# A change to a kernel

A Trainium2 kernel in Tile for eight cores. Each change is traced through the code before it is run; then its result is given, and at the end why.

## The inputs

From the reference program:

~~~python
D_MODEL = 1024
BATCH = 1
SEQ = 256
DEPTH = 1
EPS = 1e-6
PLE_DIM = 256
ATTN_HEADS = 16
HEAD_DIM = 64
ATTN_WIDTH = ATTN_HEADS * HEAD_DIM
MOBA_BLOCK = 256
MOBA_TOPK = 3
Q_CHUNK = 32
SSM_INNER = 2 * D_MODEL
SSM_HEADDIM = 64
SSM_HEADS = SSM_INNER // SSM_HEADDIM
SSM_GROUPS = 4
SSM_STATE = 128
SSM_CONV = 4
SSM_CHUNK = 128
CONV_DIM = SSM_INNER + 2 * SSM_GROUPS * SSM_STATE
DT_MIN = 0.001
DT_MAX = 0.1
D_FF = -(-8 * D_MODEL // (3 * 256)) * 256
IN_SPLITS = (ATTN_WIDTH, ATTN_WIDTH, ATTN_WIDTH, SSM_INNER, CONV_DIM, SSM_HEADS, D_MODEL, D_MODEL)
IN_DIM = sum(IN_SPLITS)
IN_OFFSETS = tuple(np.cumsum(IN_SPLITS)[:-1].tolist())
kernel_name = "hybrid_moba_mamba2_gated_block"
_drawn_inputs = setup_float32
def setup_float32(seed: int = 0) -> dict:
    key = jax.random.key(0)
    ks = jax.random.split(key, 24)
    f32 = jnp.float32
    def normal(k, shape, scale):
        return jax.random.normal(k, shape, f32) * scale
    def gain(k, shape):
        return 1.0 + 0.02 * jax.random.normal(k, shape, f32)
    dt0 = jnp.exp(jax.random.uniform(ks[9], (DEPTH, SSM_HEADS), f32, math.log(DT_MIN), math.log(DT_MAX)))
    return {
        "x": normal(ks[0], (BATCH, SEQ, D_MODEL), 1.0),
        "p": normal(ks[1], (DEPTH, BATCH, SEQ, PLE_DIM), 1.0),
        "ln1_g": gain(ks[2], (DEPTH, D_MODEL)),
        "w_in": normal(ks[3], (DEPTH, D_MODEL, IN_DIM), D_MODEL ** -0.5),
        "q_norm_g": gain(ks[4], (DEPTH, HEAD_DIM)),
        "k_norm_g": gain(ks[5], (DEPTH, HEAD_DIM)),
        "w_o_attn": normal(ks[6], (DEPTH, ATTN_WIDTH, D_MODEL), ATTN_WIDTH ** -0.5),
        "conv_w": normal(ks[7], (DEPTH, SSM_CONV, CONV_DIM), SSM_CONV ** -0.5),
        "conv_b": normal(ks[8], (DEPTH, CONV_DIM), 0.02),
        "dt_bias": dt0 + jnp.log(-jnp.expm1(-dt0)),
        "a_log": jnp.log(jax.random.uniform(ks[10], (DEPTH, SSM_HEADS), f32, 1.0, 16.0)),
        "d_skip": gain(ks[11], (DEPTH, SSM_HEADS)),
        "ssm_norm_g": gain(ks[12], (DEPTH, SSM_INNER)),
        "w_o_ssm": normal(ks[13], (DEPTH, SSM_INNER, D_MODEL), SSM_INNER ** -0.5),
        "w_out": normal(ks[14], (DEPTH, D_MODEL, D_MODEL), D_MODEL ** -0.5),
        "ln2_g": gain(ks[15], (DEPTH, D_MODEL)),
        "w_gate_up": normal(ks[16], (DEPTH, D_MODEL, 2 * D_FF), D_MODEL ** -0.5),
        "w_down": normal(ks[17], (DEPTH, D_FF, D_MODEL), D_FF ** -0.5),
        "ln3_g": gain(ks[18], (DEPTH, D_MODEL)),
        "w_ple_gate": normal(ks[19], (DEPTH, D_MODEL, D_MODEL), D_MODEL ** -0.5),
        "w_ple_proj": normal(ks[20], (DEPTH, PLE_DIM, D_MODEL), PLE_DIM ** -0.5),
    }
def setup_float32(seed=0):
    import zlib
    import numpy as np
    out = dict(_drawn_inputs(seed))
    spreads = {}
    factors = {'ln1_g': 3.549,
     'q_norm_g': 8.0,
     'k_norm_g': 8.0,
     'conv_b': 4.29,
     'd_skip': 7.98,
     'ssm_norm_g': 6.063,
     'ln2_g': 4.598,
     'ln3_g': 8.0}
    for name, (base, spread) in spreads.items():
        noise = np.random.default_rng([zlib.crc32(name.encode()), seed]).standard_normal(out[name].shape)
        drawn = base * np.exp(spread * noise) if base else spread * noise
        out[name] = __import__('jax').numpy.asarray(drawn.astype(out[name].dtype))
    for name, factor in factors.items():
        out[name] = (out[name] * factor).astype(out[name].dtype)
    return out
def setup_inputs():
    return {k: jnp.asarray(v).astype(jnp.bfloat16) for k, v in setup_float32(0).items()}
~~~

## The kernel

This version passes the check below.

~~~python
import contextlib
import concourse.bass as bass
from concourse import mybir
BF = mybir.dt.bfloat16
FH = mybir.dt.float16
F32 = mybir.dt.float32
AF = mybir.ActivationFunctionType
OP = mybir.AluOpType
AX = mybir.AxisListType
NEG = -1.0e30
EPS = 1e-6
SH = ("core_a", "core_b", "hbm")
def input_shard_spec():
    return {
        "w_o_attn": (None, SH, None),
        "w_o_ssm": (None, SH, None),
        "w_down": (None, SH, None),
        "dt_bias": (None, SH),
        "a_log": (None, SH),
        "d_skip": (None, SH),
        "ssm_norm_g": (None, SH),
    }
def kernel(tc, ins, outs):
    nc = tc.nc
    G = [list(range(8))]
    out = outs[0][0]
    x = ins["x"][0]
    V, S, P, T = nc.vector, nc.scalar, nc.gpsimd, nc.tensor
    D = nc.sync
    pid = D.partition_id()
    with (
        tc.sbuf_pool(name="sb", bufs=1) as pool,
        tc.tile_pool(name="ps", bufs=8, space=bass.MemoryType.PSUM) as pp,
        contextlib.ExitStack() as stk,
    ):
        def sb(shape, dt, name):
            return pool.tile(shape, dt, name=name)
        nps = [0]
        def psum(shape, dt=F32):
            nps[0] += 1
            return pp.tile(shape, dt, name=f"p{nps[0]}", tag="b")
        def bc(ap, axis, n):
            a = ap.unsqueeze(axis)
            shp = list(a.shape)
            shp[axis] = n
            return a.to_broadcast(shp)
        def table(name):
            return S.preload_act_table_set(name)
        def after(later, earlier, kind=mybir.DependencyClass.NoSync):
            li = getattr(later, "ins", later)
            ei = getattr(earlier, "ins", earlier)
            tc.add_manual_dep(li, ei.name, mybir.DependencyInfo(kind, mybir.DependencyReason.DATA), reason="order")
        table("natural_log_exp_and_others")
        xt = sb([128, 2, 1024], BF, "xt")
        xv = x.rearrange("(c p) d -> p c d", p=128)
        for c in range(2):
            S.dma_start(out=xt[:, c, :], in_=xv[:, c, :])
        stg = sb([8, 128], BF, "stg")
        S.dma_start(out=stg[:], in_=ins["ln1_g"][0].rearrange("(a c) -> a c", c=128))
        wi = ins["w_in"][0].rearrange("(k p) n -> p k n", p=128)
        def loadw(name, off, n):
            t = sb([128, 8, n], BF, name)
            D.dma_start(out=t[:], in_=wi[:, :, bass.ds(off, n)])
            return t
        wdt = loadw("wdt", pid * 4 + 8192, 4)
        wx = loadw("wx", pid * 256 + 5120, 256)
        grp = pid // 2
        cst = sb([4, 4, 128], BF, "cst")
        cw = ins["conv_w"][0]
        D.dma_start(out=cst[:, 0:2, :].rearrange("k i c -> k (i c)"), in_=cw[:, bass.ds(pid * 256, 256)])
        D.dma_start(out=cst[:, 2:4, :], in_=cw[:, 2048:3072].rearrange("k (b c) -> k b c", b=2)[:, :, bass.ds(grp * 128, 128)])
        cbr = sb([1, 4, 128], BF, "cbr")
        cb = ins["conv_b"]
        D.dma_start(out=cbr[:, 0:2, :].rearrange("o a b -> o (a b)"), in_=cb[:, bass.ds(pid * 256, 256)])
        D.dma_start(out=cbr[:, 2:4, :], in_=cb[:, 2048:3072].rearrange("k (b c) -> k b c", b=2)[:, :, bass.ds(grp * 128, 128)])
        wB = loadw("wB", grp * 128 + 7168, 128)
        wC = loadw("wC", grp * 128 + 7680, 128)
        wz = loadw("wz", pid * 256 + 3072, 256)
        wq = loadw("wq", pid * 128, 128)
        wk = loadw("wk", pid * 128 + 1024, 128)
        wos = sb([128, 2, 1024], BF, "wos")
        D.dma_start(out=wos[:], in_=ins["w_o_ssm"][0].rearrange("(a p) n -> p a n", p=128))
        wv = loadw("wv", pid * 128 + 2048, 128)
        wg = loadw("wg", pid * 256 + 8224, 256)
        xrow = sb([32, 1024], BF, "xrow")
        D.dma_start(out=xrow[:], in_=x[bass.ds(pid * 32, 32), :])
        prow = sb([32, 256], BF, "prow")
        D.dma_start(out=prow[:], in_=ins["p"][0, 0][bass.ds(pid * 32, 32), :])
        woa = sb([128, 1024], BF, "woa")
        D.dma_start(out=woa[:], in_=ins["w_o_attn"][0])
        wout = sb([128, 8, 1024], BF, "wout")
        wov = ins["w_out"][0].rearrange("(k p) n -> p k n", p=128)
        for q in range(4):
            D.dma_start(out=wout[:, 2 * q:2 * q + 2, :], in_=wov[:, 2 * q:2 * q + 2, :])
        wgu = sb([128, 8, 2, 352], BF, "wgu")
        guv = ins["w_gate_up"][0].rearrange("(k p) (u n) -> p k u n", p=128, u=2)
        idf = sb([128, 128], F32, "idf")
        P.memset(idf[:], 1.0)
        P.affine_select(out=idf[:], in_=idf[:], compare_op=OP.is_equal, fill=0.0, base=0, pattern=[[-1, 128]], channel_multiplier=1)
        row = sb([1, 16], BF, "row")
        P.dma_start(out=row[:, 0:4], in_=ins["a_log"][:])
        P.dma_start(out=row[:, 4:8], in_=ins["dt_bias"][:])
        stq = sb([2, 128], BF, "stq")
        P.dma_start(out=stq[0:1, :].rearrange("o (j d) -> o j d", j=2), in_=bc(ins["q_norm_g"][:], 1, 2))
        P.dma_start(out=stq[1:2, :].rearrange("o (j d) -> o j d", j=2), in_=bc(ins["k_norm_g"][:], 1, 2))
        dcol = sb([4, 1], BF, "dcol")
        P.dma_start(out=dcol[:], in_=ins["d_skip"][0].unsqueeze(1))
        stg2 = sb([18, 128], BF, "stg2")
        P.dma_start(out=stg2[16:18, :], in_=ins["ssm_norm_g"][0].rearrange("(a c) -> a c", c=128))
        P.dma_start(out=stg2[0:8, :], in_=ins["ln2_g"][0].rearrange("(a c) -> a c", c=128))
        P.dma_start(out=stg2[8:16, :], in_=ins["ln3_g"][0].rearrange("(a c) -> a c", c=128))
        trih = sb([128, 128], FH, "trih")
        P.memset(trih[:], 1.0)
        P.affine_select(out=trih[:], in_=trih[:], compare_op=OP.is_ge, fill=0.0, base=0, pattern=[[1, 128]], channel_multiplier=-1)
        truh = sb([128, 128], FH, "truh")
        P.memset(truh[:], 1.0)
        P.affine_select(out=truh[:], in_=truh[:], compare_op=OP.is_gt, fill=0.0, base=0, pattern=[[-1, 128]], channel_multiplier=1)
        msQ = sb([128, 128], BF, "msQ")
        P.memset(msQ[:], 0.0)
        P.affine_select(out=msQ[:], in_=msQ[:], compare_op=OP.is_ge, fill=NEG, base=0, pattern=[[-1, 128]], channel_multiplier=1)
        sel = sb([4, 256], BF, "sel")
        P.memset(sel[:], 1.0)
        P.affine_select(out=sel[:], in_=sel[:], compare_op=OP.is_ge, fill=0.0, base=0, pattern=[[1, 256]], channel_multiplier=-64)
        P.affine_select(out=sel[:], in_=sel[:], compare_op=OP.is_ge, fill=0.0, base=63, pattern=[[-1, 256]], channel_multiplier=64)
        mhalf = sb([128, 1], F32, "mhalf")
        P.memset(mhalf[:], -0.5)
        ES = mybir.EngineType
        stk.enter_context(tc.manual_schedule(engines={ES.PE, ES.Activation, ES.DVE}))
        ones = sb([128, 512], BF, "ones")
        V.memset(ones[:], 1.0)
        eps = sb([128, 1], F32, "eps")
        V.memset(eps[:], EPS)
        half = sb([1, 256], BF, "half")
        V.memset(half[:], 0.5)
        raw = sb([128, 260], FH, "raw")
        V.memset(raw[:, 0:3], 0.0)
        blk = sb([128, 128], BF, "blk")
        V.memset(blk[:], 0.0)
        V.memset(blk[0:64, 0:64], 1.0)
        V.memset(blk[64:128, 64:128], 1.0)
        def warm(n):
            pw = psum([128, 512])
            for _ in range(n):
                T.matmul(pw[:], lhsT=ones[:, 0:128], rhs=ones[:], start=True, stop=True)
        def rsqrt(dst, src, n):
            S.activation(dst, src, AF.Ln, scale=1.0 / n, bias=eps[0:dst.shape[0], :])
            return S.activation(dst, dst, AF.Exp, scale=-0.5)
        warm(9)
        junk = sb([128, 2, 1024], BF, "junk")
        ssx = [sb([128, 2], F32, f"ssx{c}") for c in range(2)]
        rsx = [sb([128, 1], F32, f"rsx{c}") for c in range(2)]
        def sumsq(c):
            n = 576 if c == 0 else 384
            S.activation(junk[:, c, 0:n], xt[:, c, 0:n], AF.Square, accum_out=ssx[c][:, 0:1])
            V.scalar_tensor_tensor(junk[:, c, n:1024], xt[:, c, n:1024], 1.0, xt[:, c, n:1024], op0=OP.mult, op1=OP.mult, accum_out=ssx[c][:, 1:2])
        def rstd(c):
            V.tensor_tensor(rsx[c][:], ssx[c][:, 0:1], ssx[c][:, 1:2], op=OP.add)
            rsqrt(rsx[c][:], rsx[c][:], 1024)
        idb = sb([128, 128], BF, "idb")
        idh = sb([128, 128], FH, "idh")
        V.tensor_copy(idb[:], idf[:])
        V.tensor_copy(idh[:], idf[:])
        sumsq(0)
        rstd(0)
        prm = sb([128, 8], F32, "prm")
        sumsq(1)
        hT = sb([128, 8, 256], FH, "hT")
        dgr = [sb([128, 128], FH, f"dgr{c}") for c in range(2)]
        pts = []
        def xpose(c):
            for lo, hi in ((0, 4), (4, 5), (5, 8)):
                pt = psum([128, hi - lo, 128])
                pts.append(pt)
                for a in range(lo, hi):
                    T.matmul(pt[:, a - lo, :], lhsT=xt[:, c, 128 * a:128 * a + 128], rhs=dgr[c][:], start=True, stop=True)
        def hmul(c):
            t = slice(128 * c, 128 * c + 128)
            V.tensor_tensor(hT[:, 0:4, t], pts[3 * c][:], bc(prm[:, 0:4], 2, 128), op=OP.mult)
            V.tensor_scalar(hT[:, 4, t], pts[3 * c + 1][:, 0, :], prm[:, 4:5], None, op0=OP.mult)
            for a in range(5, 8):
                S.activation(hT[:, a, t], pts[3 * c + 2][:, a - 5, :], AF.Copy, scale=prm[:, a:a + 1])
        V.tensor_scalar(dgr[0][:], idh[:], rsx[0][:], None, op0=OP.mult)
        xpose(0)
        pst = psum([128, 8], BF)
        T.transpose(pst[:], stg[:], idb[0:8, 0:8])
        rstd(1)
        V.tensor_copy(prm[:], pst[:])
        S.activation(dgr[1][:], idh[:], AF.Copy, scale=rsx[1][:])
        hmul(0)
        xpose(1)
        hmul(1)
        warm(1)
        def projT(dst, w, c0, n=128, ks=range(8)):
            for k in ks:
                T.matmul(dst, lhsT=w[:, k, c0:c0 + n], rhs=hT[:, k, :], start=(k == 0), stop=(k == 7))
        pcw = psum([128, 26], BF)
        for i in range(4):
            T.transpose(pcw[:, 4 * i:4 * i + 4], cst[:, i, :], idb[0:4, 0:4])
        T.transpose(pcw[:, 16:18], stq[:], idb[0:2, 0:2])
        for i in range(4):
            T.transpose(pcw[:, 18 + 2 * i:19 + 2 * i], cbr[:, i, :], idb[0:1, 0:1])
        pdt = psum([128, 16])
        T.matmul(pdt[:, 8:16], lhsT=ones[0:1, 0:128], rhs=row[:, 0:8], start=True, stop=True)
        for c in range(2):
            for k in range(8):
                T.matmul(pdt[:, 4 * c:4 * c + 4], lhsT=hT[:, k, 128 * c:128 * c + 128], rhs=wdt[:, k, :], start=(k == 0), stop=False)
            T.matmul(pdt[:, 4 * c:4 * c + 4], lhsT=ones[0:1, 0:128], rhs=row[:, 4:8], start=False, stop=True)
        cwh = sb([128, 26], F32, "cwh")
        V.tensor_scalar(cwh[:, 0:16], pcw[:, 0:16], 0.5, None, op0=OP.mult)
        for i in range(18, 26, 2):
            V.tensor_scalar(cwh[:, i:i + 1], pcw[:, i:i + 1], 0.5, None, op0=OP.mult)
        gq = sb([128, 2], F32, "gq")
        V.tensor_scalar(gq[:, 0:1], pcw[:, 16:17], 0.125, None, op0=OP.mult)
        V.tensor_copy(gq[:, 1:2], pcw[:, 17:18])
        dgt = sb([128, 4, 128], FH, "dgt")
        def dtap(i, e):
            if e is V:
                V.tensor_scalar(dgt[:, i, :], idh[:], cwh[:, 12 + i:13 + i], None, op0=OP.mult)
            else:
                S.activation(dgt[:, i, :], idh[:], AF.Copy, scale=cwh[:, 12 + i:13 + i])
        dtap(0, S)
        dtap(1, S)
        dtap(2, V)
        dtr = sb([128, 16], F32, "dtr")
        V.tensor_copy(dtr[:], pdt[:])
        dtn = sb([128, 8], F32, "dtn")
        V.scalar_tensor_tensor(dtn[:], dtr[:, 0:8], -1.0, dtr[:, 0:8], op0=OP.mult, op1=OP.min)
        eA = sb([128, 4], F32, "eA")
        S.activation(eA[:], dtr[:, 8:12], AF.Exp)
        S.activation(dtn[:], dtn[:], AF.Exp)
        S.activation(dtn[:], dtn[:], AF.Ln, bias=1.0)
        dtap(3, V)
        dts = sb([128, 8], F32, "dts")
        V.scalar_tensor_tensor(dts[:], dtr[:, 0:8], 0.0, dtn[:], op0=OP.max, op1=OP.add)
        av = sb([128, 8], F32, "av")
        V.scalar_tensor_tensor(av[:].rearrange("p (c h) -> p c h", c=2), dts[:].rearrange("p (c h) -> p c h", c=2), -1.0, bc(eA[:], 1, 2), op0=OP.mult, op1=OP.mult)
        V.tensor_scalar(av[:], av[:], -60000.0, None, op0=OP.max)
        ah = sb([128, 8], FH, "ah")
        V.tensor_copy(ah[:], av[:])
        dA = sb([128, 8, 128], FH, "dA")
        for i in range(3, 8):
            P.tensor_scalar(dA[:, i, :], truh[:], av[:, i:i + 1], None, op0=OP.mult)
        def dA_act(i):
            S.activation(dA[:, i, :], truh[:], AF.Copy, scale=av[:, i:i + 1])
        u = [sb([128, 2, 256], F32, f"u{i}") for i in range(2)]
        pcv = []
        def tap0(i):
            S.activation(u[i // 2][:, i % 2, :], pcv[i][:], AF.Identity, scale=cwh[:, 4 * i + 3:4 * i + 4], bias=cwh[:, 18 + 2 * i:19 + 2 * i])
        def taps(i):
            for k in (2, 1, 0):
                d = 3 - k
                o = u[i // 2][:, i % 2, d:256]
                V.scalar_tensor_tensor(o, pcv[i][:, 0:256 - d], cwh[:, 4 * i + k:4 * i + k + 1], o, op0=OP.mult, op1=OP.add)
        for w, c0 in ((wx, 0), (wx, 128), (wB, 0), (wC, 0)):
            pcv.append(psum([128, 256]))
            projT(pcv[-1][:], w, c0)
        tap0(0)
        dA_act(0)
        dA_act(1)
        tap0(1)
        dA_act(2)
        tap0(2)
        table("exp_and_others")
        S.copy(raw[:, 3:259], pcv[3][:])
        taps(0)
        taps(1)
        taps(2)
        dec = sb([128, 2, 4, 128], BF, "dec")
        pR = []
        def decay(c):
            pR.append(psum([128, 4, 128]))
            for h in range(4):
                T.matmul(pR[c][:, h, :], lhsT=dA[:, 4 * c + h, :], rhs=trih[:], start=True, stop=True)
        xc = sb([128, 4, 256], BF, "xc")
        ths = [sb([128, 2, 256], F32, f"th{i}") for i in range(3)]
        def tanh(src, sc, th):
            S.activation(th, src, AF.Tanh, scale=sc)
        def glu(src, dst, th):
            V.scalar_tensor_tensor(dst, th, 1.0, src, op0=OP.add, op1=OP.mult)
        tanh(u[0][:], 1.0, ths[0][:])
        decay(0)
        pE = psum([128, 280])
        T.matmul(pE[:, 276:280], lhsT=truh[:], rhs=ah[:, 0:4], start=True, stop=True)
        for h in range(4):
            o = 64 * (h % 2)
            T.matmul(pE[o:o + 64, 128 * (h // 2):128 * (h // 2) + 128], lhsT=ah[:, 4 + h:5 + h].to_broadcast([128, 64]), rhs=trih[:], start=True, stop=True)
        for j in range(2):
            T.matmul(pE[:, 256 + j:257 + j], lhsT=sel[:, 128 * j:128 * j + 128], rhs=dcol[:], start=True, stop=True)
        T.matmul(pE[:, 258:276], lhsT=stg2[:], rhs=idb[0:18, 0:18], start=True, stop=True)
        pz = psum([128, 2, 256])
        projT(pz[:, 0, :], wz, 0)
        pu = psum([128, 256])
        T.matmul(pu[:], lhsT=cbr[0:1, 3, :], rhs=half[:], start=True, stop=False)
        for k in range(4):
            T.matmul(pu[:], lhsT=dgt[:, k, :], rhs=raw[:, k:k + 256], start=False, stop=(k == 3))
        decay(1)
        projT(pz[:, 1, :], wz, 128)
        glu(u[0][:], xc[:, 0:2, :], ths[0][:])
        tanh(u[1][:, 0, :], 1.0, ths[1][:, 0, :])
        tanh(pu[:], 1.0, ths[1][:, 1, :])
        glu(u[1][:, 0, :], xc[:, 2, :], ths[1][:, 0, :])
        glu(pu[:], xc[:, 3, :], ths[1][:, 1, :])
        small = sb([128, 20], F32, "small")
        V.tensor_copy(small[:], pE[:, 256:276])
        dsk, prm2 = small[:, 0:2], small[:, 2:20]
        dgd = sb([128, 2, 128], BF, "dgd")
        for j in range(2):
            V.tensor_scalar(dgd[:, j, :], idb[:], dsk[:, j:j + 1], None, op0=OP.mult)
        S.activation(dec[:, 0, :, :], pR[0][:], AF.Exp)
        S.activation(dec[:, 1, :, :], pR[1][:], AF.Exp)
        dtw = sb([128, 4], F32, "dtw")
        S.activation(dtw[:], pE[:, 276:280], AF.Exp)
        pxt = psum([128, 2, 256], BF)
        for c in range(2):
            for i in range(2):
                T.transpose(pxt[:, c, 128 * i:128 * i + 128], xc[:, i, 128 * c:128 * c + 128], idb[:])
        pcb = psum([128, 3, 128])
        BT, CT = xc[:, 2, :], xc[:, 3, :]
        for n, (s0, l0) in enumerate(((0, 0), (1, 1), (0, 1))):
            T.matmul(pcb[:, n, :], lhsT=BT[:, 128 * s0:128 * s0 + 128], rhs=CT[:, 128 * l0:128 * l0 + 128], start=True, stop=True)
        pqk = psum([128, 2, 256])
        projT(pqk[:, 0, :], wq, 0)
        projT(pqk[:, 1, :], wk, 0)
        wosg = sb([128, 2, 1024], BF, "wosg")
        for i, j in ((0, 0), (1, 0), (0, 512)):
            P.tensor_scalar(wosg[:, i, j:j + 512], wos[:, i, j:j + 512], prm2[:, 16 + i:17 + i], None, op0=OP.mult)
        E1 = sb([128, 2, 128], F32, "E1")
        S.activation(E1[:].rearrange("p a b -> p (a b)"), pE[:, 0:256], AF.Exp)
        cbs = sb([128, 3, 128], BF, "cbs")
        V.tensor_tensor(cbs[:, 0:2, :], pcb[:, 0:2, :], bc(trih[:], 1, 2), op=OP.mult)
        tanh(pz[:], 0.5, ths[2][:])
        S.copy(cbs[:, 2, :], pcb[:, 2, :])
        table("natural_log_exp_and_others")
        S.activation(wosg[:, 1, 512:1024], wos[:, 1, 512:1024], AF.Copy, scale=prm2[:, 17:18])
        gm = sb([128, 2, 4, 128], BF, "gm")
        for c in range(2):
            V.tensor_tensor(gm[:, c, :, :], dec[:, c, :, :], bc(cbs[:, c, :], 1, 4), op=OP.mult)
        xdt = sb([128, 2, 4, 64], BF, "xdt")
        V.tensor_tensor(xdt[:].rearrange("p c h d -> p (c h) d"), pxt[:].rearrange("p c (h d) -> p (c h) d", d=64), bc(dts[:], 2, 64), op=OP.mult)
        V.tensor_tensor(dtw[:], dtw[:], dts[:, 0:4], op=OP.mult)
        xdw = sb([128, 4, 64], BF, "xdw")
        V.tensor_tensor(xdw[:], pxt[:, 0, :].rearrange("p (h d) -> p h d", d=64), bc(dtw[:], 2, 64), op=OP.mult)
        sz = u[0]
        glu(pz[:], sz[:], ths[2][:])
        sqk = sb([128, 2, 256], BF, "sqk")
        S.activation(sqk[:], pqk[:], AF.Square)
        pvv = psum([128, 2, 128])
        pms = psum([128, 2, 256])
        pyo = psum([128, 2, 128])
        pyd = psum([128, 2, 256])
        def proj_v(c):
            for k in range(8):
                T.matmul(pvv[:, c, :], lhsT=hT[:, k, 128 * c:128 * c + 128], rhs=wv[:, k, :], start=(k == 0), stop=(k == 7))
        proj_v(0)
        for j in range(2):
            T.matmul(pyd[:, j, :], lhsT=dgd[:, j, :], rhs=xc[:, j, :], start=(j == 0), stop=False, skip_group_check=True)
        for c in range(2):
            for h in range(4):
                o = 64 * (h % 2)
                T.matmul(pyd[o:o + 64, h // 2, 128 * c:128 * c + 128], lhsT=xdt[:, c, h, :], rhs=gm[:, c, h, :], start=False, stop=True, skip_group_check=True)
        T.matmul(pms[:], lhsT=blk[:], rhs=sqk[:], start=True, stop=True)
        for j in range(2):
            T.matmul(pyo[:, j, :], lhsT=xdw[:, 2 * j:2 * j + 2, :], rhs=cbs[:, 2, :], start=True, stop=True)
        proj_v(1)
        pg = [psum([128, 256])]
        projT(pg[0][:], wg, 0, ks=range(0, 4))
        rqk = sb([128, 2, 256], F32, "rqk")
        rsqrt(rqk[:], pms[:], 64)
        yz = sb([128, 2, 256], BF, "yz")
        V.scalar_tensor_tensor(yz[:, :, 0:128], pyd[:, :, 0:128], 0.5, sz[:, :, 0:128], op0=OP.mult, op1=OP.mult)
        y1 = sb([128, 2, 128], F32, "y1")
        V.tensor_tensor(y1[:], pyo[:], E1[:], op=OP.mult)
        V.tensor_tensor(y1[:], y1[:], pyd[:, :, 128:256], op=OP.add)
        V.scalar_tensor_tensor(yz[:, :, 128:256], y1[:], 0.5, sz[:, :, 128:256], op0=OP.mult, op1=OP.mult)
        qk = sb([128, 2, 256], FH, "qk")
        for i in range(2):
            V.scalar_tensor_tensor(qk[:, i, :], pqk[:, i, :], gq[:, i:i + 1], rqk[:, i, :], op0=OP.mult, op1=OP.mult)
        vt = sb([128, 2, 128], BF, "vt")
        S.copy(vt[:], pvv[:])
        pS = [None, None]
        pm = [sb([128, 2, 256], FH, f"pm{h}") for h in range(2)]
        smx = [sb([128, 2], F32, f"smx{h}") for h in range(2)]
        ssm = [sb([128, 2], F32, f"ssm{h}") for h in range(2)]
        dgs = sb([128, 2, 2, 128], FH, "dgs")
        PT = sb([128, 2, 3, 128], FH, "PT")
        att = sb([128, 256], BF, "att")
        def scores():
            for h in range(2):
                o = 64 * h
                pS[h] = psum([128, 384])
                for c in range(2):
                    n, b0 = 128 * (c + 1), 128 * c
                    T.matmul(pS[h][:, b0:b0 + n], lhsT=qk[o:o + 64, 0, 128 * c:128 * c + 128], rhs=qk[o:o + 64, 1, 0:n], start=(c == 0), stop=False, skip_group_check=True)
            for h in range(2):
                for c in range(2):
                    T.matmul(pS[h][:, 256 * c:256 * c + 128], lhsT=idb[:], rhs=msQ[:], start=False, stop=True, skip_group_check=True)
        def rowmax(h):
            for c in range(2):
                n, b0 = 128 * (c + 1), 128 * c
                V.tensor_reduce(smx[h][:, c:c + 1], pS[h][:, b0:b0 + n], axis=AX.X, op=OP.max, negate=True)
        def rowexp(h):
            for c in range(2):
                n, b0 = 128 * (c + 1), 128 * c
                S.activation(pm[h][:, c, 0:n], pS[h][:, b0:b0 + n], AF.Exp, bias=smx[h][:, c:c + 1], accum_out=ssm[h][:, c:c + 1])
        def diags(h):
            V.reciprocal(ssm[h][:], ssm[h][:])
            for c in range(2):
                V.tensor_scalar(dgs[:, h, c, :], idh[:], ssm[h][:, c:c + 1], None, op0=OP.mult)
        def probs(h):
            p = psum([128, 3, 128])
            for n, (c, kc) in enumerate(((0, 0), (1, 0), (1, 1))):
                T.matmul(p[:, n, :], lhsT=pm[h][:, c, 128 * kc:128 * kc + 128], rhs=dgs[:, h, c, :], start=True, stop=True)
            S.copy(PT[:, h, :, :], p[:])
        sg = sb([128, 8, 2, 32], FH, "sg")
        rg = sb([128, 8, 2, 32], FH, "rg")
        gc = sb([128, 2, 256], F32, "gc")
        sqy = sb([128, 2, 256], BF, "sqy")
        P.tensor_tensor(sqy[:], yz[:], yz[:], op=OP.mult)
        def rowproj(dst, mm, vs, hooks={}):
            for b in range(4):
                po = [psum([128, 2, 256])] if b < 3 else [psum([128, 1, 256]) for _ in range(2)]
                for q in range(2):
                    mm(po[q] if b == 3 else po[0], 0 if b == 3 else q, 2 * b + q)
                for i, t in enumerate(po):
                    w = 2 // len(po)
                    a = 2 * b + i * w
                    d = dst[a // 4] if len(dst) == 2 else dst[0]
                    a = a % 4 if len(dst) == 2 else a
                    (V.tensor_copy if (b, i) in vs else S.copy)(d[:, :, a:a + w, :].rearrange("p s a t -> p a s t"), t[:].rearrange("p a (s t) -> p a s t", t=32))
                for f in hooks.get(b, ()):
                    f()
        sB = sb([128, 8, 9, 32], BF, "sB")
        rB = sb([128, 8, 9, 32], BF, "rB")
        sa = [sb([128, 8, 4, 32], BF, f"sa{i}") for i in range(2)]
        ra = [sb([128, 8, 4, 32], BF, f"ra{i}") for i in range(2)]
        def mm_b(po, q, a):
            for j in range(2):
                T.matmul(po[:, q, :], lhsT=wosg[:, j, 128 * a:128 * a + 128], rhs=yz[:, j, :], start=(j == 0), stop=(j == 1))
        def mm_a(po, q, a):
            T.matmul(po[:, q, :], lhsT=woa[:, 128 * a:128 * a + 128], rhs=att[:], start=True, stop=True)
        lastB = []
        def put_ss():
            pss = psum([128, 256])
            for j in range(2):
                T.matmul(pss[:], lhsT=ones[:, 0:128], rhs=sqy[:, j, :], start=(j == 0), stop=(j == 1))
            lastB.append(V.tensor_copy(sB[:, :, 8, :], pss[:].rearrange("p (s t) -> p s t", t=32)))
        flat = "p r a t -> p r (a t)"
        with tc.collective(replica_groups=G, shared_outs=[rB[:], ra[0][:], ra[1][:], rg[:]], sems=4) as cc:
            rowproj([sB], mm_b, ((0, 0), (2, 0), (3, 0)), {0: [scores, lambda: rowmax(0)], 1: [lambda: rowexp(0), lambda: rowmax(1), lambda: rowexp(1)], 2: [lambda: diags(0), lambda: diags(1), put_ss]})
            incB = cc.remote_dma_broadcast_einops(rB[:].rearrange(flat), sB[:].rearrange(flat), remote_sem=cc.sems[0], rearrange="R p S f -> S p R f")
            projT(pg[0][:], wg, 0, ks=range(4, 8))
            probs(0)
            probs(1)
            V.tensor_scalar(gc[:, 0, :], pg[0][:], -80.0, None, op0=OP.max)
            pg.append(psum([128, 256]))
            projT(pg[1][:], wg, 128, ks=range(0, 4))
            pat = psum([128, 256])
            for h in range(2):
                o = 64 * h
                T.matmul(pat[o:o + 64, :], lhsT=vt[:, 0, o:o + 64], rhs=PT[:, h, 0:2, :], start=True, stop=False, skip_group_check=True)
                T.matmul(pat[o:o + 64, 128:256], lhsT=vt[:, 1, o:o + 64], rhs=PT[:, h, 2, :], start=False, stop=True, skip_group_check=True)
            S.copy(att[:], pat[:])
            S.activation(gc[:, 0, :], gc[:, 0, :], AF.Exp, scale=-1.0)
            projT(pg[1][:], wg, 128, ks=range(4, 8))
            inca = []
            def send_a(i):
                inca.append(cc.remote_dma_broadcast_einops(ra[i][:].rearrange(flat), sa[i][:].rearrange(flat), remote_sem=cc.sems[1 + i], rearrange="R p S f -> S p R f"))
            S.activation(gc[:, 0, :], gc[:, 0, :], AF.Ln, bias=1.0)
            V.tensor_scalar(gc[:, 1, :], pg[1][:], -80.0, None, op0=OP.max)
            S.activation(gc[:, 1, :], gc[:, 1, :], AF.Exp, scale=-1.0)
            rowproj(sa, mm_a, ((0, 0), (3, 0), (3, 1)), {1: [lambda: send_a(0)]})
            send_a(1)
            S.activation(gc[:, 1, :], gc[:, 1, :], AF.Ln, bias=1.0)
            cc.wait_inc(cc.sems[0], incB, acquire=[rB[:]])
            rsg = sb([128, 4, 32], F32, "rsg")
            rbp = rB[:, :, 8, :].rearrange("p (g e) t -> p g e t", e=2)
            V.tensor_tensor(rsg[:], rbp[:, :, 0, :], rbp[:, :, 1, :], op=OP.add)
            S.activation(rsg[:], rsg[:], AF.Ln, scale=1.0 / 512, bias=eps[:])
            rsb = sb([128, 4, 32], BF, "rsb")
            S.activation(rsb[:], rsg[:], AF.Exp, scale=-0.5)
            trg = S.activation(sg[:].rearrange("p s i t -> p i s t"), gc[:].rearrange("p i (s t) -> p i s t", t=32), AF.Exp, scale=-1.0)
            incg = cc.remote_dma_broadcast_einops(rg[:].rearrange(flat), sg[:].rearrange(flat), remote_sem=cc.sems[3], rearrange="R p S f -> S p R f")
            for i in range(2):
                cc.wait_inc(cc.sems[1 + i], inca[i], acquire=[ra[i][:]])
            cc.wait_inc(cc.sems[3], incg, acquire=[rg[:]])
        pxr = psum([128, 8, 32], BF)
        for a in range(8):
            T.transpose(pxr[:, a, :], xrow[:, 128 * a:128 * a + 128], idb[0:32, 0:32])
        x0 = sb([128, 8, 32], F32, "x0")
        V.tensor_copy(x0[:], pxr[:])
        ppr = psum([128, 2, 32], BF)
        for a in range(2):
            T.transpose(ppr[:, a, :], prow[:, 128 * a:128 * a + 128], idb[0:32, 0:32])
        pT = sb([128, 2, 32], BF, "pT")
        V.tensor_copy(pT[:], ppr[:])
        def late(t, dst, src, tr):
            i = D.dma_start(out=dst, in_=src)
            after(i, tr, mybir.DependencyClass.Sync)
        wpg = sb([128, 8, 1024], BF, "wpg")
        wpv = ins["w_ple_gate"][0].rearrange("(k p) n -> p k n", p=128)
        for (q, u), tr in (((0, 0), lastB[0]), ((1, 0), trg), ((0, 1), trg), ((1, 1), trg)):
            late(wgu, wgu[:, 4 * q:4 * q + 4, u, :], guv[:, 4 * q:4 * q + 4, u, bass.ds(pid * 352, 352)], tr)
        wd = sb([128, 3, 1024], BF, "wd")
        dv = ins["w_down"][0]
        late(wd, wd[0:96, 2, :], dv[256:352, :], trg)
        warm(6)
        rn = sb([128, 8, 8, 32], BF, "rn")
        pya = [psum([128, 128]) for _ in range(2)]
        pyb = psum([128, 256])
        def sum_a(q):
            for r in range(8):
                T.matmul(pya[q][:], lhsT=idb[:], rhs=ra[q][:, r, :, :], start=(r == 0), stop=(r == 7))
        sum_a(0)
        for r in range(0, 8, 2):
            V.tensor_tensor(rn[:, r:r + 2, :, :], rB[:, r:r + 2, 0:8, :], rsb[:, r // 2, :].unsqueeze(1).unsqueeze(1).to_broadcast([128, 2, 8, 32]), op=OP.mult)
            for q in range(2):
                T.matmul(pyb[:], lhsT=idb[:], rhs=rn[:, r + q, :, :], start=(r + q == 0), stop=(r + q == 7))
        sum_a(1)
        m1 = sb([128, 8, 32], F32, "m1")
        m2 = sb([128, 8, 32], F32, "m2")
        mT = sb([128, 8, 32], BF, "mT")
        def gated(dst, src, lo, n):
            V.tensor_tensor(dst.rearrange("p (r i) t -> p r (i t)", i=2), src.rearrange("p (r f) -> p r f", f=64), rg[:, lo:lo + n, :, :].rearrange("p r i t -> p r (i t)"), op=OP.mult)
        gated(m1[:, 0:4, :], pya[0][:], 0, 2)
        gated(m2[:], pyb[:], 4, 4)
        V.tensor_tensor(mT[:, 0:4, :], m1[:, 0:4, :], m2[:, 0:4, :], op=OP.add)
        gated(m1[:, 4:8, :], pya[1][:], 2, 2)
        V.tensor_tensor(mT[:, 4:8, :], m1[:, 4:8, :], m2[:, 4:8, :], op=OP.add)
        px1 = psum([128, 8, 32])
        for k in range(8):
            for a in range(8):
                T.matmul(px1[:, a, :], lhsT=wout[:, k, 128 * a:128 * a + 128], rhs=mT[:, k, :], start=(k == 0 and a == 0), stop=(k == 7), skip_group_check=True)
        x1b = [sb([128, 4, 32], BF, f"x1b{i}") for i in range(2)]
        x1 = sb([128, 8, 32], F32, "x1")
        xa = [sb([128, 8, 4, 32], BF, f"xa{i}") for i in range(2)]
        ra1 = sb([128, 8, 32], F32, "ra1")
        with tc.collective(replica_groups=G, shared_outs=[xa[0][:], xa[1][:], ra1[:]], sems=3) as cc:
            incx = []
            for i in range(2):
                h4 = slice(4 * i, 4 * i + 4)
                V.tensor_tensor(x1b[i][:], px1[:, h4, :], x0[:, h4, :], op=OP.add)
                incx.append(cc.remote_dma_broadcast_einops(xa[i][:].rearrange(flat), x1b[i][:].rearrange("p a t -> p (a t)"), remote_sem=cc.sems[i], repeat="R p f -> S p R f"))
            trx = V.tensor_tensor(x1[:], px1[:], x0[:], op=OP.add)
            sq1 = sb([128, 8, 32], BF, "sq1")
            S.activation(sq1[:], x1[:], AF.Square)
            warm(3)
            ps1 = psum([128, 32])
            for a in range(8):
                T.matmul(ps1[:], lhsT=ones[:, 0:128], rhs=sq1[:, a, :], start=(a == 0), stop=(a == 7))
            r1 = sb([128, 32], F32, "r1")
            trH = rsqrt(r1[:], ps1[:], 1024)
            table("exp_and_others")
            incr = cc.remote_dma_broadcast_einops(ra1[:], r1[:], remote_sem=cc.sems[2], repeat="R p f -> S p R f")
            for i in range(2):
                cc.wait_inc(cc.sems[i], incx[i], acquire=[xa[i][:]])
            cc.wait_inc(cc.sems[2], incr, acquire=[ra1[:]])
        late(wd, wd[:, 0, :], dv[0:128, :], trx)
        late(wd, wd[:, 1, :], dv[128:256, :], trH)
        for q in range(4):
            late(wpg, wpg[:, 2 * q:2 * q + 2, :], wpv[:, 2 * q:2 * q + 2, :], trH)
        wpp = sb([128, 2, 1024], BF, "wpp")
        late(wpp, wpp[:], ins["w_ple_proj"][0].rearrange("(k p) n -> p k n", p=128), trH)
        for k in range(8):
            V.tensor_scalar(wgu[:, k, :, :], wgu[:, k, :, :], prm2[:, k:k + 1], None, op0=OP.mult)
        warm(2)
        hid = sb([128, 3, 256], BF, "hid")
        R = ra1[:].rearrange("p r t -> p (r t)")
        def plefold(k):
            V.tensor_scalar(wpg[:, k, :], wpg[:, k, :], prm2[:, 8 + k:9 + k], None, op0=OP.mult)
        def plefold_act(k):
            S.activation(wpg[:, k, :], wpg[:, k, :], AF.Copy, scale=prm2[:, 8 + k:9 + k])
        for j in range(3):
            n = 128 if j < 2 else 96
            pgu = []
            for u in range(2):
                pgu.append(psum([128, 256]))
                for k in range(8):
                    T.matmul(pgu[u][0:n, :], lhsT=wgu[:, k, u, 128 * j:128 * j + n], rhs=xa[k // 4][:, :, k % 4, :], start=(k == 0), stop=(k == 7))
            gr = sb([128, 256], F32, f"gr{j}")
            V.tensor_tensor(gr[0:n, :], pgu[0][0:n, :], R[0:n, :], op=OP.mult)
            tg = sb([128, 256], F32, f"tg{j}")
            S.activation(tg[0:n, :], gr[0:n, :], AF.Tanh, scale=0.5)
            if j == 1:
                plefold_act(0)
            if j == 2:
                plefold_act(5)
                plefold(1)
            V.scalar_tensor_tensor(gr[0:n, :], tg[0:n, :], 1.0, gr[0:n, :], op0=OP.add, op1=OP.mult)
            ur = sb([128, 256], F32, f"ur{j}")
            V.tensor_tensor(ur[0:n, :], pgu[1][0:n, :], R[0:n, :], op=OP.mult)
            V.scalar_tensor_tensor(hid[0:n, j, :], gr[0:n, :], 0.5, ur[0:n, :], op0=OP.mult, op1=OP.mult)
        for k in range(2, 5):
            plefold(k)
        sD = [sb([128, 8, 4, 32], BF, f"sD{i}") for i in range(2)]
        rD = [sb([128, 8, 4, 32], BF, f"rD{i}") for i in range(2)]
        pod = [psum([128, 2, 256]) for _ in range(3)] + [psum([128, 1, 256]) for _ in range(2)]
        incD = []
        with tc.collective(replica_groups=G, shared_outs=[rD[0][:], rD[1][:]], sems=2) as cc:
            for js in ((0, 1), (2,)):
                for a in range(8):
                    t = pod[a // 2] if a < 6 else pod[a - 3]
                    q = a % 2 if a < 6 else 0
                    for j in js:
                        n = 128 if j < 2 else 96
                        T.matmul(t[:, q, :], lhsT=wd[0:n, j, 128 * a:128 * a + 128], rhs=hid[0:n, j, :], start=(j == 0 and q == 0), stop=(j == 2), skip_group_check=True)
                    if js[0] == 2 and (a % 2 == 1 or a == 6):
                        lo, w = (a - 1, 2) if a < 6 else (a, 1)
                        (V.tensor_copy if a in (1, 6, 7) else S.copy)(sD[lo // 4][:, :, lo % 4:lo % 4 + w, :].rearrange("p s a t -> p a s t"), t[:].rearrange("p a (s t) -> p a s t", t=32))
                    if js[0] == 2 and a in (3, 7):
                        i = a // 4
                        incD.append(cc.remote_dma_broadcast_einops(rD[i][:].rearrange(flat), sD[i][:].rearrange(flat), remote_sem=cc.sems[i], rearrange="R p S f -> S p R f"))
            for i in range(2):
                cc.wait_inc(cc.sems[i], incD[i], acquire=[rD[i][:]])
        for k in range(6, 8):
            plefold(k)
        warm(4)
        ppj = psum([128, 256])
        for k in range(2):
            for j in range(4):
                T.matmul(ppj[32 * j:32 * j + 32, :], lhsT=pT[:, k, :], rhs=wpp[:, k, 256 * j:256 * j + 256], start=(k == 0), stop=(k == 1), tile_position=(0, 32 * j))
        warm(1)
        pdn = [psum([128, 128]) for _ in range(2)]
        x2b = sb([128, 8, 32], BF, "x2b")
        sq2 = sb([128, 8, 32], BF, "sq2")
        for q in range(2):
            h4 = slice(4 * q, 4 * q + 4)
            for r in range(8):
                T.matmul(pdn[q][:], lhsT=idb[:], rhs=rD[q][:, r, :, :], start=(r == 0), stop=(r == 7))
            V.tensor_tensor(x2b[:, h4, :].rearrange("p a t -> p (a t)"), x1[:, h4, :].rearrange("p a t -> p (a t)"), pdn[q][:], op=OP.add)
        S.activation(sq2[:, 0:4, :], x2b[:, 0:4, :], AF.Square)
        V.tensor_tensor(sq2[:, 4:8, :], x2b[:, 4:8, :], x2b[:, 4:8, :], op=OP.mult)
        pgt = psum([128, 256])
        def gate(ks):
            for k in ks:
                for j in range(4):
                    T.matmul(pgt[32 * j:32 * j + 32, :], lhsT=x2b[:, k, :], rhs=wpg[:, k, 256 * j:256 * j + 256], start=(k == 0), stop=(k == 7), tile_position=(0, 32 * j))
        gate(range(0, 5))
        ps2 = psum([128, 1])
        for k in range(8):
            for j in range(4):
                T.matmul(ps2[32 * j:32 * j + 32, :], lhsT=sq2[:, k, :], rhs=ones[:, 0:1], start=(k == 0), stop=(k == 7), tile_position=(0, 32 * j))
        r2 = sb([128, 1], F32, "r2")
        pj2 = sb([128, 256], F32, "pj2")
        V.tensor_scalar(pj2[:], ppj[:], 0.5, None, op0=OP.mult)
        V.tensor_scalar(r2[:], ps2[:], 4.0 / 1024, 4.0 * EPS, op0=OP.mult, op1=OP.add)
        P.tensor_tensor(r2[:], r2[:], mhalf[:, 0:1], op=OP.pow)
        gate(range(5, 8))
        pxt2 = psum([128, 256])
        for a in range(8):
            j, q = a // 2, a % 2
            T.matmul(pxt2[32 * j:32 * j + 32, 128 * q:128 * q + 128], lhsT=x2b[:, a, :], rhs=idb[:], start=True, stop=True, tile_position=(0, 32 * j))
        tg3 = sb([128, 256], F32, "tg3")
        S.activation(tg3[:], pgt[:], AF.Tanh, scale=r2[:, 0:1])
        V.scalar_tensor_tensor(tg3[:], tg3[:], 1.0, pj2[:], op0=OP.add, op1=OP.mult)
        fo = sb([128, 256], BF, "fo")
        V.tensor_tensor(fo[:], tg3[:], pxt2[:], op=OP.add)
        fa = [rB[:, :, 0:8, :].rearrange(flat), rn[:].rearrange(flat)]
        hp = [slice(64 * i, 64 * i + 64) for i in range(2)]
        with tc.collective(replica_groups=G, shared_outs=[fa[i][hp[i], :, :] for i in range(2)], sems=2) as cc:
            inc = [cc.remote_dma_broadcast_einops(fa[i][hp[i], :, :], fo[hp[i], :], remote_sem=cc.sems[i], repeat="R p f -> S p R f") for i in range(2)]
            for i in range(2):
                cc.wait_inc(cc.sems[i], inc[i], acquire=[fa[i][hp[i], :, :]])
        ov = out.rearrange("(r t) (j c) -> j t r c", t=32, c=256)
        for j in range(4):
            (D if j % 2 == 0 else S).dma_start(out=ov[j], in_=fa[j // 2][32 * j:32 * j + 32, :, :])
~~~

## The check

Each version is built for the chip and then run in the instruction-level simulator with its race detector on. The run must end, and the outputs must be finite and agree with the reference within bounds. A version can fail by a data race, a semaphore race, a deadlock, NaN or inf, wrong values, a read of memory that it has not written, or a refusal by the build. The simulator fills memory that was never written with NaN and refuses most reads of bytes that still belong to an earlier tile. Tile gives a tile its slot at its first write; tiles of one tag take their slots in the order in which the code first writes them, while other ready work may be reordered; a deadlock over slots is found when the kernel is built.

## Change 1, to the kernel above

~~~diff
--- before.py
+++ after.py
@@ -445,7 +445,12 @@
                 T.matmul(pss[:], lhsT=ones[:, 0:128], rhs=sqy[:, j, :], start=(j == 0), stop=(j == 1))
             lastB.append(V.tensor_copy(sB[:, :, 8, :], pss[:].rearrange("p (s t) -> p s t", t=32)))
         flat = "p r a t -> p r (a t)"
-        with tc.collective(replica_groups=G, shared_outs=[rB[:], ra[0][:], ra[1][:], rg[:]], sems=4) as cc:
+        xa = [sb([128, 8, 4, 32], BF, f"xa{i}") for i in range(2)]
+        ra1 = sb([128, 8, 32], F32, "ra1")
+        rD = [sb([128, 8, 4, 32], BF, f"rD{i}") for i in range(2)]
+        one = contextlib.ExitStack()
+        cc = one.enter_context(tc.collective(replica_groups=G, shared_outs=[rB[:], ra[0][:], ra[1][:], rg[:], xa[0][:], xa[1][:], ra1[:], rD[0][:], rD[1][:]], sems=9))
+        with contextlib.nullcontext():
             rowproj([sB], mm_b, ((0, 0), (2, 0), (3, 0)), {0: [scores, lambda: rowmax(0)], 1: [lambda: rowexp(0), lambda: rowmax(1), lambda: rowexp(1)], 2: [lambda: diags(0), lambda: diags(1), put_ss]})
             incB = cc.remote_dma_broadcast_einops(rB[:].rearrange(flat), sB[:].rearrange(flat), remote_sem=cc.sems[0], rearrange="R p S f -> S p R f")
             projT(pg[0][:], wg, 0, ks=range(4, 8))
@@ -532,14 +537,12 @@
                 T.matmul(px1[:, a, :], lhsT=wout[:, k, 128 * a:128 * a + 128], rhs=mT[:, k, :], start=(k == 0 and a == 0), stop=(k == 7), skip_group_check=True)
         x1b = [sb([128, 4, 32], BF, f"x1b{i}") for i in range(2)]
         x1 = sb([128, 8, 32], F32, "x1")
-        xa = [sb([128, 8, 4, 32], BF, f"xa{i}") for i in range(2)]
-        ra1 = sb([128, 8, 32], F32, "ra1")
-        with tc.collective(replica_groups=G, shared_outs=[xa[0][:], xa[1][:], ra1[:]], sems=3) as cc:
+        with contextlib.nullcontext():
             incx = []
             for i in range(2):
                 h4 = slice(4 * i, 4 * i + 4)
                 V.tensor_tensor(x1b[i][:], px1[:, h4, :], x0[:, h4, :], op=OP.add)
-                incx.append(cc.remote_dma_broadcast_einops(xa[i][:].rearrange(flat), x1b[i][:].rearrange("p a t -> p (a t)"), remote_sem=cc.sems[i], repeat="R p f -> S p R f"))
+                incx.append(cc.remote_dma_broadcast_einops(xa[i][:].rearrange(flat), x1b[i][:].rearrange("p a t -> p (a t)"), remote_sem=cc.sems[4 + i], repeat="R p f -> S p R f"))
             trx = V.tensor_tensor(x1[:], px1[:], x0[:], op=OP.add)
             sq1 = sb([128, 8, 32], BF, "sq1")
             S.activation(sq1[:], x1[:], AF.Square)
@@ -550,10 +553,10 @@
             r1 = sb([128, 32], F32, "r1")
             trH = rsqrt(r1[:], ps1[:], 1024)
             table("exp_and_others")
-            incr = cc.remote_dma_broadcast_einops(ra1[:], r1[:], remote_sem=cc.sems[2], repeat="R p f -> S p R f")
+            incr = cc.remote_dma_broadcast_einops(ra1[:], r1[:], remote_sem=cc.sems[6], repeat="R p f -> S p R f")
             for i in range(2):
-                cc.wait_inc(cc.sems[i], incx[i], acquire=[xa[i][:]])
-            cc.wait_inc(cc.sems[2], incr, acquire=[ra1[:]])
+                cc.wait_inc(cc.sems[4 + i], incx[i], acquire=[xa[i][:]])
+            cc.wait_inc(cc.sems[6], incr, acquire=[ra1[:]])
         late(wd, wd[:, 0, :], dv[0:128, :], trx)
         late(wd, wd[:, 1, :], dv[128:256, :], trH)
         for q in range(4):
@@ -592,10 +595,9 @@
         for k in range(2, 5):
             plefold(k)
         sD = [sb([128, 8, 4, 32], BF, f"sD{i}") for i in range(2)]
-        rD = [sb([128, 8, 4, 32], BF, f"rD{i}") for i in range(2)]
         pod = [psum([128, 2, 256]) for _ in range(3)] + [psum([128, 1, 256]) for _ in range(2)]
         incD = []
-        with tc.collective(replica_groups=G, shared_outs=[rD[0][:], rD[1][:]], sems=2) as cc:
+        with contextlib.nullcontext():
             for js in ((0, 1), (2,)):
                 for a in range(8):
                     t = pod[a // 2] if a < 6 else pod[a - 3]
@@ -608,9 +610,10 @@
                         (V.tensor_copy if a in (1, 6, 7) else S.copy)(sD[lo // 4][:, :, lo % 4:lo % 4 + w, :].rearrange("p s a t -> p a s t"), t[:].rearrange("p a (s t) -> p a s t", t=32))
                     if js[0] == 2 and a in (3, 7):
                         i = a // 4
-                        incD.append(cc.remote_dma_broadcast_einops(rD[i][:].rearrange(flat), sD[i][:].rearrange(flat), remote_sem=cc.sems[i], rearrange="R p S f -> S p R f"))
+                        incD.append(cc.remote_dma_broadcast_einops(rD[i][:].rearrange(flat), sD[i][:].rearrange(flat), remote_sem=cc.sems[7 + i], rearrange="R p S f -> S p R f"))
             for i in range(2):
-                cc.wait_inc(cc.sems[i], incD[i], acquire=[rD[i][:]])
+                cc.wait_inc(cc.sems[7 + i], incD[i], acquire=[rD[i][:]])
+        one.close()
         for k in range(6, 8):
             plefold(k)
         warm(4)
~~~

### Trace

1. The hunks, in the diff's order.
 - Hunk 1: `xa`, `ra1` and `rD` are created before the first collective. That collective becomes a held context `one`, with nine shared outputs and `sems=9`; its old body runs under `contextlib.nullcontext()`.
 - Hunk 2: the later creation of `xa` and `ra1` and the second `tc.collective(... sems=3)` go. The two `x1b` broadcasts move from `cc.sems[i]` to `cc.sems[4 + i]`.
 - Hunk 3: the `r1` broadcast and its wait move from semaphore 2 to 6; the `xa` waits move to `4 + i`.
 - Hunk 4: the later creation of `rD` and the third `tc.collective(... sems=2)` go.
 - Hunk 5: the `rD` broadcasts and waits move to `7 + i`, and `one.close()` comes before the folds of k = 6 and 7.
 No shape, PSUM tag, matmul flag or arithmetic line is altered.

2. Names and Python scope. `xa`, `ra1` and `rD` are used first in the second and third blocks, and all three now exist before those lines under the same names. `cc` is bound by `one.enter_context(...)`. `send_a` reads `cc` when called, inside the first block, where it is the merged object. The next rebinding is the final `with tc.collective(...) as cc`, which stands after `one.close()`. Blocks 2 and 3 therefore address the merged object, and the last block its own.

3. Context nesting. `stk` holds the manual schedule, entered before `one`. `one.close()` runs before the end of the body, so the inner context leaves first. The final collective opens after the close, so no two collectives are open at once. This closes on `one.close()`.

4. Semaphore indices, by hand.
 - Block 1: `incB` on 0; `inca[0]` on 1 and `inca[1]` on 2; `incg` on 3.
 - Block 2: i = 0 gives 4, i = 1 gives 5, and `incr` has 6.
 - Block 3: a = 3 gives i = 0 and semaphore 7; a = 7 gives i = 1 and semaphore 8.
 The highest index is 8 and `sems=9` provides 0 to 8. Each is used by one broadcast statement and one wait: `incB` with 0, `inca[i]` with 1 + i, `incg` with 3, `incx[i]` with 4 + i, `incr` with 6, `incD[i]` with 7 + i.

5. Can a fast peer's increment for a later block satisfy an earlier wait? A core ahead of the others could send `x1b` while a slower one still waits for `rg`. That increment lands on 4 or 5, while the slower core waits on 3. A peer sending `sD` early lands on 7 or 8. No index is shared, so no different increment can meet a wait. The Trainium skill's DMA page asks for one semaphore per in-flight transfer slot, and this arrangement gives each broadcast statement its own.

6. The removed entries to collectives 2 and 3 carried handshakes over their destinations. What did these protect? They assured a sender that each peer's `xa`, `ra1` and `rD` were free to be overwritten. Those tiles are now listed in the first entry. Does any core touch them locally between that entry and the remote write?
 - `xa`: its only reader is the `pgu` matmul, after the `xa` waits.
 - `ra1`: read through `R` in the gate and up products, after the wait on 6.
 - `rD`: read by the `pdn` matmuls, after the waits on 7 and 8.
 No local instruction writes any of the three. Each is filled once in the kernel, so one early permission suffices.

7. Could their memory still belong to an earlier tile at the first entry? Every tile comes from `pool`, opened with `bufs=1`, under its own name, and `sb` passes no shared tag. Is there room for all of them without sharing? Summed bytes per partition:
 - loads and constants through `wgu`: about 65,350;
 - constants, `junk`, `hT` and diagonals: to about 79,600;
 - SSM and attention scratch through `sqy`: to about 124,200;
 - `sB`, `rB`, `sa`, `ra`: to about 141,600;
 - `wpg`, `wd`, `rn`, `m1`, `m2` and their neighbours: to about 172,700;
 - `xa`, `ra1`, `wpp`, `hid`, `gr`, `tg`, `ur`, `sD`, `rD`: to about 203,100;
 - the tail through `fo`: about 206,600.
 The limit is about 208 KiB. The set fits with every tile resident, and the diff adds no tile: 4,096 + 1,024 + 4,096 bytes only move to an earlier place in the list. No reuse of bytes is forced.

8. Reads before arrival. In the first trip of the gate loop, j = 0, k = 0 reads `xa[0][:, :, 0, :]`; the last, j = 2, k = 7, reads `xa[1][:, :, 3, :]`. Both follow `cc.wait_inc(cc.sems[4 + i], incx[i], acquire=[xa[i][:]])` for i = 0 and 1. The down sums read `rD[q]` for r = 0 to 7 after `cc.wait_inc(cc.sems[7 + i], ...)`. Each acquire names the whole tile read, so no unwritten byte is reached.

9. Reads while the collective is still open. `ra`, `rg`, `rB`, `xa` and `ra1` are now consumed before the close. Is a shared output readable only after the exit? The first block already reads `rB[:, :, 8, :]` into `rsg` right after `cc.wait_inc(cc.sems[0], incB, acquire=[rB[:]])`, inside the context. The acquire is therefore what gives access, and every moved read has one before it.

10. Circular waits across cores. `x1b` needs `px1`, which needs `ra`, `rB` and `rg`; these come from block 1 sends, none of which waits on block 2. `sD` needs `hid`, which needs `xa` and `ra1`; no block 2 send waits on `rD`. Each wait follows its own send in code order. The merged entry waits only for buffers that have no earlier user, so the graph of the eight cores stays acyclic. How the context places its exit work is not printed, but the close follows all nine waits.

11. Ordinary DMAs now inside the open context: `late(...)` writes `wgu`, `wd`, `wpg` and `wpp` through D. None is a shared output. Their Sync edges come from `lastB[0]`, `trg`, `trx` and `trH`, all earlier local compute instructions. No crossbar transpose is issued anywhere, so the Trainium skill's hang between transposes and remote writes has no counterpart here.

12. The final collective reuses `rB` and `rn`. A peer that is ahead must not overwrite `rB` here while the `rn` products still read it. That collective keeps its own entry with `shared_outs=[fa[i][hp[i], :, :] ...]`, so permission is given afresh after the local readers. The merged collective's writes to `rB` were complete at semaphore 0. `one.close()` comes after every wait on its semaphores.

13. Semaphore supply: nine at once against four before. The Trainium skill's overview gives 256 per core, and Tile's own processors use 27, so the count leaves ample room. Any smaller cap inside the collective builder is not in the printed lines.

14. Weighing. No fault follows from the printed lines. The riskiest new access is a peer's remote write into `xa`, `ra1` or `rD` with no handshake at its own block. It is closed by the merged `shared_outs=[... xa[0][:], xa[1][:], ra1[:], rD[0][:], rD[1][:]]`, together with the single use of those tiles. The residual doubt is builder behaviour over a long-lived collective. The forecast is a pass.

Verdict before the run: it passes the check (chance of passing: 77 in 100).

### Result

The version deadlocked.

~~~text
concourse.bass_interp.DeadlockException: Deadlock detected!
Tile ra1_569 (needed by I-573, InstRemoteDMABroadcastHostgenTriggerAnt from kernel.py::452) is waiting for a slot of tag 'ra1' (without tag= or offset=, a tile's tag is its name) of pool 'sb' (bufs=1); all of that tag's slots are held by ra1_566.
If the tiles on a line above must be live at the same time, raise bufs= for their tag or give some of them another tag.
Core 0, ins I-629, InstRemoteDMABroadcastHostgenTriggerAnt from kernel.py::455 deadlocked waiting for instruction I-573, InstRemoteDMABroadcastHostgenTriggerAnt from kernel.py::452 to complete in instruction I-629
Core 0, ins I-672, InstRemoteDMABroadcastHostgenTriggerAnt from kernel.py::472 deadlocked waiting for instruction I-573, InstRemoteDMABroadcastHostgenTriggerAnt from kernel.py::452 to complete in instruction I-672
Core 0, ins I-672, InstRemoteDMABroadcastHostgenTriggerAnt from kernel.py::472 deadlocked waiting for instruction I-629, InstRemoteDMABroadcastHostgenTriggerAnt from kernel.py::455 to start in instruction I-672
Core 0, ins I-683, InstRemoteDMABroadcastHostgenTriggerAnt from kernel.py::472 deadlocked waiting for instruction I-573, InstRemoteDMABroadcastHostgenTriggerAnt from kernel.py::452 to complete in instruction I-683
Core 0, ins I-683, InstRemoteDMABroadcastHostgenTriggerAnt from kernel.py::472 deadlocked waiting for instruction I-672, InstRemoteDMABroadcastHostgenTriggerAnt from kernel.py::472 to start in instruction I-683
Core 0, ins I-685, InstRemoteWaitInc from kernel.py::479 deadlocked waiting for instruction I-629, InstRemoteDMABroadcastHostgenTriggerAnt from kernel.py::455 to complete in instruction I-685
Core 0, ins I-685, InstRemoteWaitInc from kernel.py::479 deadlocked waiting for instruction I-573, InstRemoteDMABroadcastHostgenTriggerAnt from kernel.py::452 to complete in instruction I-685
[cut]
~~~

## Trying a fix

The message has two tiles under tag `ra1` of pool `sb`, bufs=1. The list `ra` is named `f"ra{i}"`, so `ra[1]` is called `ra1`; the statistic `ra1 = sb([128, 8, 32], F32, "ra1")` has that name too. Counting creations, `ra1_566` is `ra[1]`, then come `xa0`, `xa1` and `ra1_569`. Line 452 is the merged `tc.collective`, whose shared outputs name both. Its I-573 needs `ra1_569` while `ra[1]` must stay live through `sum_a(1)`. Lines 455 (`incB`), 472 (`send_a`) and 479 (wait on semaphore 0) follow behind it; the message is cut there. Previously the second entry came after `ra[1]`'s last read. Adding `ra1[:]` to the first list set it off. The two need separate slots: a new name costs 1,024 bytes, whereas bufs=2 would enlarge the pool. No other name in `sb` repeats.

~~~diff
--- before.py
+++ after.py
@@ -447,5 +447,5 @@
         flat = "p r a t -> p r (a t)"
         xa = [sb([128, 8, 4, 32], BF, f"xa{i}") for i in range(2)]
-        ra1 = sb([128, 8, 32], F32, "ra1")
+        ra1 = sb([128, 8, 32], F32, "rstat1")
         rD = [sb([128, 8, 4, 32], BF, f"rD{i}") for i in range(2)]
         one = contextlib.ExitStack()
~~~

With its own tag, the F32 tile gets a slot while `ra[1]` stays live, so the merged entry can start and lines 455, 472 and 479 lose their blocker. The new slot adds 1,024 bytes; a full recount gives about 206,900 of about 212,800 bytes per partition. The nine semaphores and the matching waits are unchanged. What remains open is whether the long-lived collective hides a second ordering fault that the deadlock kept from showing, which seems less likely than a pass. Chance of passing: 85 in 100.

The patched version passed the check.

The run confirms the name clash: with the F32 tile renamed `rstat1`, the check passes, and no second fault shows. The patched version was not run on a chip. The patch cures the fault, adds no order and keeps the merged collective with its nine semaphores. It gives up the shared slot, 1,024 bytes per partition. No other name in `sb` repeats, so no further place needs mending.

## Why change 1 failed

The rule comes from the message itself: "without tag= or offset=, a tile's tag is its name". `sb` passes `name=` alone, so equal names mean one slot, whatever Python variables hold the tiles. Such a slot is handed on after the last access to its earlier tile.

Before the change, the F32 tile was first needed by the second collective, whose entry stands after `sum_a(1)` in the code. The two tiles therefore took turns, and that order alone made the repeated name harmless.

On a chip. The build stops while the instructions are being ordered, so no program exists and nothing reaches a chip.

The trace in hindsight. Step 7 went wrong: "Every tile comes from `pool`, opened with `bufs=1`, under its own name, and `sb` passes no shared tag." The names were taken as distinct without expanding `f"ra{i}"`. Its total counted two tiles where one slot of 2,048 bytes served both, so "No reuse of bytes is forced" was false.

Step 6 repeats the error: it looked for local accesses to the Python variable `ra1`, and did not ask who held the bytes of its tag. Step 10, "buffers that have no earlier user", is false for the same reason: the slot's earlier user was `ra[1]`, whose last reader, `sum_a(1)`, waits for block 1's own sends. Its conclusion that the graph stays acyclic falls with it, and so does step 14's "No fault follows from the printed lines".

Listing the expanded names next to the new `shared_outs` would have shown the pair before the run. The scope check in step 2 covered Python variables, not tile names.

To carry over. When a change moves the first use of a tile of a `bufs=1` pool earlier, as a merged `shared_outs` does, expand every formatted name in the pool and check that no tile of the same tag is still in use there, since tiles that took turns in one slot would have to be live together.
